# A change to a kernel

A Trainium2 kernel in raw Bass. Each change is traced through the code before it is run; then its result is given, and at the end why.

## The inputs

From the reference program:

~~~python
D_MODEL = 1024
BATCH = 1
SEQ = 256
DEPTH = 2
HEAD_DIM = 64
N_HEADS = D_MODEL // HEAD_DIM
A_HEADS = N_HEADS // 2
A_BRANCHES = ((128, 1), (512, 4), (2048, 16))
B_HEADS = N_HEADS - A_HEADS
B_Q_RANK = D_MODEL // 4
IDX_HEADS = 8
IDX_DIM = 32
TOPK_MAX = 256
C_HEADS = N_HEADS
C_KV_HEADS = C_HEADS // 8
C_WINDOW = 128
D_FF = 2816
NUM_BUCKETS = 32
MAX_DISTANCE = 2048
BLOCK = 128
EPS = 1e-6
N_EVEN = (DEPTH + 1) // 2
N_ODD = DEPTH // 2
A_W = A_HEADS * HEAD_DIM
B_W = B_HEADS * HEAD_DIM
EVEN_SIZES = (A_W, A_W, A_W, B_Q_RANK, B_W, B_W, IDX_DIM, IDX_HEADS)
EVEN_IN = sum(EVEN_SIZES)
ODD_SIZES = (C_HEADS * HEAD_DIM, C_KV_HEADS * HEAD_DIM, C_KV_HEADS * HEAD_DIM)
ODD_IN = sum(ODD_SIZES)
F32 = jnp.float32
GRID_W = 64
CTX_LEN = 256
NA_HEADS = 6
NA_WIN_R = 8
NA_WIN_C = 16
SG_GROUPS = 4
SG_CHUNK = 128
GQA_Q_HEADS = 6
GQA_KV_HEADS = 2
Q_BLOCK = 128
ROPE_THETA = 10000.0
D_A = NA_HEADS * HEAD_DIM
D_B = SG_GROUPS * HEAD_DIM
D_C = GQA_Q_HEADS * HEAD_DIM
def setup_inputs(seed=0):
    out = dict(first_inputs(seed))
    for name, value in second_inputs(seed + 1).items():
        if name != "x":
            out[name + "_2"] = value
    return out
def setup_inputs(seed=0):
    import zlib
    import numpy as np
    out = dict(_drawn_inputs(seed))
    spreads = {}
    factors = {'final_g': 2.779,
     'hyb_cq_g': 3.558,
     'swa_sinks': 4.459,
     'b_mod_2': 3.31,
     'rpb_2': 8.0,
     'b_s_2': 8.0,
     'g_sgu_2': 8.0,
     'g_q_2': 8.0,
     'g_k_2': 8.0,
     'g_out_2': 8.0}
    for name, (base, spread) in spreads.items():
        noise = np.random.default_rng([zlib.crc32(name.encode()), seed]).standard_normal(out[name].shape)
        drawn = base * np.exp(spread * noise) if base else spread * noise
        out[name] = jnp.asarray(drawn.astype(out[name].dtype))
    for name, factor in factors.items():
        out[name] = (out[name] * factor).astype(out[name].dtype)
    return out
~~~

## The kernel

This version passes the check below. Parts that the changes do not touch are left out, as marked.

~~~python
import math
from contextlib import ExitStack
import numpy as np
# ... lines 4 to 9 stand in the diff
P = 128
D = 1024
KT = D // P
S = 256
FF = 2816
FB = FF // P
HD = 64
# ... lines 17 to 19 left out
NEG = -1.0e30
TAKEN = -3.0e38
TOPK = 64
# ... lines 23 to 28 stand in the diff
             ("g_out", 16), ("ln1_g", 16), ("ln1_b", 16), ("ln2_g", 16), ("ln2_b", 16), ("cond", 16)]
VEC = {}
_at = 0
for _name, _n in VEC_PARTS:
    VEC[_name] = _at
# ... lines 34 to 49 left out
    half = np.arange(P) // HD
# ... lines 51 to 59 left out
    count = (dist <= 128).astype(int) + (dist % 4 == 0) + (dist % 16 == 0)
# ... lines 61 to 64 left out
    col = 63 - np.arange(P) % 64
# ... lines 66 to 85 left out
    def take(self, name, n):
        base = self.n.get(name, 0)
        self.n[name] = base + n
        return base
def tiles_cols(n):
    return -(-n // UC)
def build_program(nc, a):
# ... lines 93 to 98 stand in the diff
        def sem(name):
            if name not in sems:
                sems[name] = ctx.enter_context(nc.semaphore(name))
            return sems[name]
        X = sb("resid", [P, KT, 2 * S])
        N = sb("normed", [P, KT, 2 * S])
# ... lines 105 to 124 stand in the diff
        mean_bank = up[0]
        sum_bank = [stat[0], stat[1], up[1]]
        head_bank = [up[0], up[1], stat[0], stat[1]]
# ... lines 128 to 131 left out
        ident, ones = cst("ident"), cst("ones")
        eps = small[:, 0:1]
        sinks = small[:, 16:32]
        GQ = small[:, 32:34]
        WX = small[:, 40:56].rearrange("p (i h) -> p i h", i=2)
        CS = small[:, 64:80].rearrange("p (s k) -> p k s", s=2)
# ... lines 138 to 146 stand in the diff
        SEL = SC[:, 5120:5632].rearrange("p (i s) -> p i s", i=2)
        SCORE = SC[:, 5632:6144].rearrange("p (i s) -> p i s", i=2)
        RELU = [SC[:, i * 256:(i + 1) * 256] for i in range(2)]
        QI = SQ
        PJE = PJ[:, :, :].rearrange("p b (u t) -> p (b u) t", u=2)
# ... lines 152 to 165 stand in the diff
            nb = sum(len(g) for g in groups)
            st = dict(kind="norm", ln=kind == "ln", groups=groups, src=src, dst=dst, gain=gain, shift=shift,
                      ready=ready, centred=centred, nb=nb, sq=cnt.take("sq", nb), ss=cnt.take("ss", len(groups)),
# ... lines 169 to 174 left out
            st["out"] = cnt.take(st["out_sem"], nb)
            st["rstd_free"] = cnt.n["rms_out"] - (0 if st["ln"] else nb) if "rms_out" in cnt.n else 0
            stages.append(st)
# ... lines 178 to 196 stand in the diff
                job["out"] = (name, cnt.take(name, 1) + 1)
                if e[0] == "resid" and e[1] is not None:
                    job["scaled"] = cnt.take("alpha", 1) + 1
# ... lines 200 to 202 left out
        def other(kind, sizes, **kw):
            st = dict(kind=kind, **kw)
            for name, n in sizes.items():
                st[name] = cnt.take(name, n)
            stages.append(st)
            return st
# ... lines 209 to 212 left out
        def in_block(b, tok=0, n=S):
# ... lines 214 to 218 left out
        def feature_job(unit, off, m, dst, q, n=S, tok=0, src=None, kts=KT, kstep=UC):
# ... lines 220 to 224 left out
        def out_jobs(toks, gain):
            jobs = []
            for b in range(KT):
                for t in toks:
                    jobs.append(dict(unit=b // 3, off=(b % 3) * P, m=P, kts=KT, kstep=UC, tm=False, n=S,
# ... lines 230 to 236 stand in the diff
                    for i in range(2):
                        tiles.append((n, h, i))
            return other("attn", dict(att_s=len(tiles), att_m=len(tiles), att_e=len(tiles), att_n=len(tiles),
                                      att_t=len(tiles), att_c=len(tiles), att_o=2 * len(pairs),
                                      att_out=len(pairs), att_add=len(tiles)),
                         pairs=pairs, tiles=tiles, **kw)
        x_ready = [("load_x", 16), ("load_con", 32)]
        for layer in range(2):
# ... lines 245 to 248 left out
            if layer == 0:
# ... lines 250 to 281 left out
                for j in range(8):
                    mix = j < 4
                    pairs.append(dict(q=(lambda i, j=j: PJE[:, (j if j < 4 else 8 + j), i * P:(i + 1) * P]),
                                      k=(lambda h, i, j=j: PJE[:, 4 + j, 0:(i + 1) * P]),
# ... lines 286 to 292 stand in the diff
                for b in range(8):
                    jobs.append(feature_job(b // 3, (b % 3) * P, P, PJE[:, b, :], True))
# ... lines 295 to 299 left out
                for j in range(8):
                    pairs.append(dict(q=(lambda i, j=j: PJE[:, j, i * P:(i + 1) * P]),
                                      k=(lambda h, i: PJE[:, 8, 0:(i + 1) * P]),
                                      v=(lambda h, s: VTE[:, s, h * HD:(h + 1) * HD]),
# ... lines 304 to 321 stand in the diff
            toks = [0, S] if both else [0]
            T = len(toks) * S
            rx = norm("ln", [range(KT)], xs(0), ns(0), modv(layer, 1, 0), modv(layer, 0, 0),
# ... lines 325 to 401 left out
        landed = [sem(f"unit_landed{i}") for i in range(RING)]
        def unit_slot(n):
            return ring[n % RING]
        def wait_all(eng, pairs):
            for name, value in pairs:
# ... lines 407 to 413 stand in the diff
            m, n = job["m"], job["n"]
# ... lines 415 to 425 left out
        def gate_tmp(c):
            t = SC[:, (c % 2) * 512:(c % 2 + 1) * 512]
            return t.rearrange("p (i t) -> p i t", i=2)
# ... lines 429 to 458 stand in the diff
            sp.wait_ge(sem("store"), 16)
        @block.gpsimd
        def _(pool):
            pool.dma_start(X[:, :, 0:S], a["x"]).then_inc(sem("load_x"), 16)
            pool.dma_start(con[:, :], a["con"]).then_inc(sem("load_con"), 16)
            pool.dma_start(vec[:, :], a["vec"]).then_inc(sem("load_con"), 16)
            pool.dma_start(OH, a["onehot"]).then_inc(sem("load_oh"), 16)
            pool.dma_start(TB, a["table"]).then_inc(sem("load_oh"), 16)
            pool.dma_start(X[:, :, S:2 * S], a["ctx"]).then_inc(sem("load_ctx"), 16)
# ... lines 468 to 477 left out
            def add_mask(region, mask, shape, done):
                pool.tensor_tensor(region, region, mask.unsqueeze(1).to_broadcast(shape), ALU.add).then_inc(
                    sem(done), 1)
            pool.dma_start(BT[:, :, :], diagonal).then_inc(sem("bt0"), 16)
            pool.wait_ge(sem("bt0"), 16)
            pool.wait_ge(sem("load_con"), 32)
# ... lines 484 to 493 stand in the diff
                nd = 0
# ... lines 495 to 506 left out
        def _(pe):
            mm = nc.tensor.matmul
            def norm_stage(st):
                if st["ln"]:
# ... lines 511 to 513 left out
                    last.then_inc(sem("mean"), 1)
                n = 0
                for g, blocks in enumerate(st["groups"]):
                    for j, b in enumerate(blocks):
                        pe.wait_ge(sem("sq"), st["sq"] + n + 1)
                        last = mm(sum_bank[g][:, 0:S], ones, SQ[:, n, :],
                                  start=j == 0, stop=j == len(blocks) - 1, skip_group_check=True)
# ... lines 521 to 564 stand in the diff
                seen = set()
                for j, job in enumerate(jobs):
                    if job["slot"] not in seen:
                        seen.add(job["slot"])
                        pe.wait_ge(landed[job["slot"] % RING], 16 * (job["slot"] // RING + 1))
# ... lines 570 to 579 left out
                    last.then_inc(sem("unit_used" if job["last"] else "proj"), 1)
# ... lines 581 to 591 left out
            def attn_stage(st):
                pairs, tiles = st["pairs"], st["tiles"]
# ... lines 594 to 612 left out
                def values(t):
# ... lines 614 to 621 left out
                    for s in range(ks):
                        t0 = P if s >= pr["keys"](0) else 0
# ... lines 624 to 629 stand in the diff
                    if 0 <= t - 2 < nt:
# ... lines 631 to 636 stand in the diff
                for tb in range(T // P):
# ... lines 638 to 644 left out
            def rope_stage(st):
                for n, (b, s) in enumerate(st["items"]):
# ... lines 647 to 649 left out
                    mm(head_bank[n % 4][:, 0:S], cst("halves"), SQ[:, n, :], start=True,
                       stop=True, skip_group_check=True).then_inc(sem("r_ss"), 1)
                for n in range(4):
                    pe.wait_ge(sem("r_y"), st["r_y"] + n + 1)
# ... lines 654 to 669 stand in the diff
            run = dict(norm=norm_stage, ffn=ffn_stage, proj=proj_stage, index=index_stage, attn=attn_stage,
                       gate=gate_stage, rope=rope_stage, mod=mod_stage)
# ... lines 672 to 674 left out
        def _(act):
            fn = nc.scalar.activation
            steps = [0]
            def link(ins):
                steps[0] += 1
                ins.then_inc(sem("act_step"), 1)
                act.wait_ge(sem("act_step"), steps[0])
            def norm_stage(st):
                wait_all(act, st["ready"])
                n = 0
                for g, blocks in enumerate(st["groups"]):
                    for b in blocks:
                        if st["ln"]:
                            act.wait_ge(sem("cen"), st["cen"] + n + 1)
                            src = st["centred"](b)
                        else:
# ... lines 691 to 696 stand in the diff
                        act.wait_ge(sem("rms_out"), st["rstd_free"])
                    link(fn(RS[:, g, :], sum_bank[g][:, 0:S], ACT.Ln,
                            bias=eps, scale=1.0 / (len(blocks) * P)))
                    fn(RS[:, g, :], RS[:, g, :], ACT.Exp, scale=-0.5).then_inc(sem("rstd"), 1)
                if st["ln"]:
                    for b in range(st["nb"]):
# ... lines 703 to 717 stand in the diff
                        act.wait_ge(sem(job["done"][0]), job["done"][1])
                        evacuate(act, j, job, lambda d, s, f: fn(d, s, ACT.Copy, scale=f)).then_inc(
# ... lines 720 to 728 left out
            def attn_stage(st):
                pairs, tiles = st["pairs"], st["tiles"]
                def exps(t):
# ... lines 732 to 750 left out
                    last.then_inc(sem("att_e"), 1)
                def copies(t):
# ... lines 753 to 756 left out
                    if b >= 2 and i == 0:
# ... lines 758 to 769 stand in the diff
                chunks = gate_chunks(st)
                for c, z in enumerate(chunks):
                    if c >= 2:
                        act.wait_ge(sem("g_z"), st["g_z"] + c - 1)
                    fn(gate_tmp(c), z, ACT.Square).then_inc(sem("g_sq"), 1)
                    act.wait_ge(sem("g_w"), st["g_w"] + c + 1)
                    fn(gate_tmp(c), gate_tmp(c), ACT.Exp, scale=-GELU_C).then_inc(sem("g_e"), 1)
# ... lines 777 to 781 left out
            def rope_stage(st):
                for n, (b, s) in enumerate(st["items"]):
                    fn(SQ[:, n, :], PJ[:, b, s * S:(s + 1) * S], ACT.Square).then_inc(sem("r_sq"), 1)
                for n, (b, s) in enumerate(st["items"]):
                    act.wait_ge(sem("r_ss"), st["r_ss"] + n + 1)
                    link(fn(SQ[:, n, :], head_bank[n % 4][:, 0:S], ACT.Ln, bias=eps,
# ... lines 788 to 796 stand in the diff
                run[st["kind"]](st)
        @block.vector
        def _(dve):
            ve = nc.vector
            steps = [0]
            def link(ins):
                steps[0] += 1
                ins.then_inc(sem("dve_step"), 1)
                dve.wait_ge(sem("dve_step"), steps[0])
            def norm_stage(st):
                if st["ln"]:
                    wait_all(dve, st["ready"])
                    dve.wait_ge(sem("mean"), st["mean"] + 1)
# ... lines 810 to 815 stand in the diff
                    for b in blocks:
                        src = st["centred"](b) if st["ln"] else st["src"](b)
                        dst = st["centred"](b) if st["ln"] else st["dst"](b)
                        ve.scalar_tensor_tensor(out=dst, in0=src, scalar=st["gain"](b), in1=RS[:, g, :],
# ... lines 820 to 848 stand in the diff
                             st["resid"](b) if st["resid"] else 0.5, st["resid"] is not None, st["scaled"] + b + 1)
            def residual(x, y, gain, post, value):
                if post:
                    ve.tensor_scalar(x, x, ALPHA, None, ALU.mult).then_inc(sem("alpha"), 1)
                    dve.wait_ge(sem("alpha"), value)
                ve.scalar_tensor_tensor(out=x, in0=y, scalar=gain, in1=x, op0=ALU.mult, op1=ALU.add).then_inc(
# ... lines 855 to 859 left out
                    dve.wait_ge(sem(job["done"][0]), job["done"][1])
# ... lines 861 to 892 left out
                last.then_inc(sem("top"), 1)
            def attn_stage(st):
                pairs, tiles = st["pairs"], st["tiles"]
                wait_all(dve, st["ready"])
                dve.wait_ge(sem(st["bias_ready"][0]), st["bias_ready"][1])
# ... lines 898 to 978 left out
            def rope_stage(st):
# ... lines 980 to 995 left out
                for n, (b, s) in enumerate(st["items"][:-1]):
                    z = PJ[:, b, s * S:(s + 1) * S]
                    dve.wait_ge(sem("r_y"), st["r_y"] + n + 1)
                    if s == 0:
# ... lines 1000 to 1005 left out
                        ve.tensor_tensor(out, p, q, ALU.add).then_inc(sem("r_out"), 1)
# ... lines 1007 to 1028 stand in the diff
            run = dict(norm=norm_stage, ffn=ffn_stage, proj=proj_stage, index=index_stage, attn=attn_stage,
                       gate=gate_stage, rope=rope_stage, mod=mod_stage)
# ... lines 1031 to 1080 left out
    for name, value in arrays.items():
        value = np.ascontiguousarray(value)
# ... lines 1083 to 1090 left out
~~~

## The check

Each version is built for the chip and then run in the instruction-level simulator with its race detector on. The run must end, and the outputs must be finite and agree with the reference within bounds. A version can fail by a data race, a semaphore race, a deadlock, NaN or inf, wrong values, a read of memory that it has not written, or a refusal by the build. The simulator fills memory that was never written with NaN and refuses most reads of bytes that still belong to an earlier tile. The race detector takes semaphore waits and drains, with what follows from them, as order. Queue order serves between TensorE's matmuls and transposes, except in the row-tile case below; on another engine it does not order a compute instruction's write after an earlier compute instruction's read, whatever the distance. It also counts as data races, when nothing orders them, two engines on one PSUM bank and 32-partition quadrant, reads included; two matmuls from different row tiles of one tiling mode into one bank and quadrant; and two Pool instructions in which different Q7 cores both read or both write the same 16 partitions, the cores being counted from each operand's start partition. A wait on an engine's compute instruction covers its earlier compute instructions. Most reads of SBUF or PSUM bytes last written under another tensor's name are refused, padding included.

## Change 1, to the kernel above

~~~diff
--- before.py
+++ after.py
@@ -4,6 +4,7 @@
 import concourse.bass as bass
 from concourse import mybir
 F32 = mybir.dt.float32
+F32R = mybir.dt.float32r
 ALU = mybir.AluOpType
 ACT = mybir.ActivationFunctionType
 AX = mybir.AxisListType
@@ -23,6 +24,8 @@
 UC = 384
 UNIT = KT * UC
 RING = 4
+SPLIT = 4
+CHUNKS = 3 * FB
 IDX_SCALE = (32 ** -0.5) * (8 ** -0.5)
 GELU_C = 2.0 * math.sqrt(2.0 / math.pi)
 VEC_PARTS = [("norm_g", 48), ("final_g", 8), ("cq_g", 2), ("b_mod", 96), ("g_sgu", 4), ("g_q", 2), ("g_k", 2),
@@ -93,6 +96,8 @@
     with ExitStack() as ctx:
         def sb(name, shape):
             return ctx.enter_context(nc.sbuf_tensor(name, shape, F32))
+        def sb_r(name, shape):
+            return ctx.enter_context(nc.sbuf_tensor(name, shape, F32R))
         def bank(name):
             return ctx.enter_context(nc.psum_tensor(name, [P, 512], F32))
         sems = {}
@@ -105,20 +110,34 @@
         ring = [sb(f"unit{i}", [P, UNIT]) for i in range(RING)]
         SQ = sb("squares", [P, KT, S])
         RS = sb("rstd", [P, 3, S])
-        SC = sb("scratch", [P, 6144])
-        PJ = sb("proj", [P, 12, 2 * S])
-        VT = sb("values", [P, 4, 512])
-        ZV = sb("gate_v", [P, 4, 256])
         BT = sb("bias", [P, 16, 256])
         vec = sb("vec", [P, NVEC])
         con = sb("con", [P, NCONST])
         WS = sb("gate_w", [P, 2, 4, P])
         BS = sb("gate_b", [P, 2, 2, P])
-        MOD = sb("mod", [P, 2, 48, 2])
+        MOD = sb("mod", [P, 2, 2, 48])
+        ROWS = sb("mod_rows", [2, 2, UC])
+        MROW = sb("mod_blocks", [48, 4, P])
         small = sb("small", [P, 256])
-        OH = SC[0:32, 0:384]
-        TB = SC[0:32, 384:400]
-        ROW = SC[0:16, 512:896]
+        with ExitStack() as mixers:
+            def mixer_sb(name, shape):
+                return mixers.enter_context(nc.sbuf_tensor(name, shape, F32))
+            SC = mixer_sb("scratch", [P, 6144])
+            PJ = mixer_sb("proj", [P, 12, 2 * S])
+            VT = mixer_sb("values", [P, 4, 512])
+            ZV = mixer_sb("gate_v", [P, 4, 256])
+        WHI = [sb_r(f"w_hi{i}", [P, D]) for i in range(SPLIT)]
+        WLO = [sb_r(f"w_lo{i}", [P, D]) for i in range(SPLIT)]
+        NHI = sb_r("normed_hi", [P, KT, S])
+        NLO = sb_r("normed_lo", [P, KT, S])
+        GHI = [sb_r(f"hidden_hi{i}", [P, S]) for i in range(2)]
+        GLO = [sb_r(f"hidden_lo{i}", [P, S]) for i in range(2)]
+        fE = [sb(f"silu{i}", [P, S]) for i in range(2)]
+        fG = [sb(f"hidden{i}", [P, S]) for i in range(2)]
+        flat = BT[:, :, :].rearrange("p h s -> p (h s)")
+        OH = flat[0:32, 0:384]
+        TB = flat[0:32, 384:400]
+        ROW = flat[0:16, 512:896]
         acc = [bank(f"acc{i}") for i in range(4)]
         up = [bank(f"up{i}") for i in range(2)]
         stat = [bank(f"stat{i}") for i in range(2)]
@@ -138,9 +157,6 @@
         CTMP = small[:, 80:96]
         ATT = small[:, 96:96 + 24].rearrange("p (b n) -> p b n", b=3)
         LNS = small[:, 128:160].rearrange("p (t n) -> p t n", t=4)
-        fE = [SC[:, i * 256:(i + 1) * 256] for i in range(2)]
-        fG = [SC[:, 512 + i * 256:768 + i * 256] for i in range(2)]
-        fT = [SC[:, 1024 + i * 256:1280 + i * 256] for i in range(2)]
         aS = [SC[:, i * 512:(i + 1) * 512] for i in range(3)]
         aP = [SC[:, 1536 + i * 512:2048 + i * 512] for i in range(3)]
         aT = [SC[:, 3072 + i * 1024:4096 + i * 1024].rearrange("p (s t) -> p s t", s=4) for i in range(2)]
@@ -152,14 +168,24 @@
         VTE = VT[:, :, :].rearrange("p (i u) n -> p i (u n)", u=2)
         NAB = BT[:, 0:12, :].rearrange("p (i h) s -> p i h s", i=2)
         scratch_rows = nc.dram_tensor("bias_rows", (16, 384), F32).ap()
+        scratch_mod = nc.dram_tensor("mod_rows_dram", (2, 2, 6 * D), F32).ap()
         def rev(ap):
             return ap[:, ::-1]
+        def at_up(u, half):
+            return half if u == 0 else 3 * u - 1 + half
+        def at_down(d):
+            return min(4 + 3 * d, CHUNKS - 1)
         cnt = Count()
         stages = []
         loads = []
+        free = []
         def add_units(name, start, n):
             loads.append((a[name], start, n))
             return cnt.take("unit", n)
+        def by_tensor(n):
+            base = cnt.take("unit_used", n)
+            free.extend(("unit_used", base + j + 1) for j in range(n))
+            return base
         def src_wait(*pairs):
             return list(pairs)
         def norm(kind, groups, src, dst, gain, shift, ready, centred=None):
@@ -178,19 +204,24 @@
             return (st["out_sem"], st["out"] + nb)
         def ffn(units, tok, ready, resid):
             st = dict(kind="ffn", tok=tok, ready=ready, resid=resid, unit=add_units(*units, FB),
-                      up=cnt.take("up", FB), exp=cnt.take("ffn_exp", FB), gated=cnt.take("gated", FB),
+                      chunk=cnt.take("chunk_used", CHUNKS), hi=cnt.take("w_hi", CHUNKS),
+                      split=cnt.take("w_split", CHUNKS), n_hi=cnt.take("n_hi", KT), n_split=cnt.take("n_split", KT),
+                      act=cnt.take("hidden", FB), g_hi=cnt.take("hidden_hi", FB), exp=cnt.take("ffn_exp", FB), gated=cnt.take("gated", FB),
                       scaled=cnt.take("alpha", KT if resid else 0), res=cnt.take("resid", 8))
+            free.extend(("w_split", st["split"] + at_down(d) + 1) for d in range(FB))
+            stages[-1]["next_ffn"] = st
             stages.append(st)
             return ("resid", st["res"] + 8)
         def proj(jobs, units, ready):
             base = add_units(*units)
+            used = by_tensor(units[2])
             last = {}
             for j, job in enumerate(jobs):
                 last[job["unit"]] = j
             for j, job in enumerate(jobs):
                 job["slot"] = base + job["unit"]
                 job["last"] = last[job["unit"]] == j
-                job["done"] = ("unit_used", base + job["unit"] + 1) if job["last"] else \
+                job["done"] = ("unit_used", used + job["unit"] + 1) if job["last"] else \
                     ("proj", cnt.take("proj", 1) + 1)
                 e = job["evac"]
                 name = "resid" if e[0] == "resid" else {"act": "evac_act", "dve": "evac_dve"}[job["eng"]]
@@ -230,7 +261,12 @@
                                      dst=X[:, b, t:t + S], src=lambda k, t=t: N[:, k, t:t + S],
                                      evac=("resid", gain(b, t)), eng="dve"))
             return jobs
-        def attention(pairs, **kw):
+        def attention(pairs, mods=None, **kw):
+            if mods is not None:
+                kw.update(mods=mods, mod_unit=add_units("mod_units", 16 * mods, 16), mod_used=by_tensor(16),
+                          mod_row=cnt.take("mod_row", 16))
+            else:
+                kw.update(mods=None)
             tiles = []
             for n, pr in enumerate(pairs):
                 for h in range(2):
@@ -286,7 +322,7 @@
                                       v=(lambda h, s, j=j: VTE[:, s, (2 * j + h) * HD:(2 * j + h + 1) * HD]),
                                       bias=(lambda h, i, j=j: BT[:, 2 * j + h, (1 - i) * P:2 * P]),
                                       keys=lambda i: i + 1, sel=not mix, sink=None, dst=N[:, j, 0:S]))
-                at = attention(pairs, ready=[("top", st["top"] + 1)] + w, bias_ready=("bias0", 1))
+                at = attention(pairs, mods=0, ready=[("top", st["top"] + 1)] + w, bias_ready=("bias0", 1))
                 r = proj(out_jobs([0], lambda b, t: None), ("even_units", 9, 3), [("att_out", at["att_out"] + 8)])[0]
             else:
                 jobs = []
@@ -304,18 +340,17 @@
                                       bias=(lambda h, i, j=j: BT[:, 8 * h + j, (1 - i) * P:2 * P]),
                                       keys=lambda i: i + 1, sel=False,
                                       sink=(lambda h, j=j: sinks[:, 8 * h + j:8 * h + j + 1]), dst=N[:, j, 0:S]))
-                at = attention(pairs, ready=w, bias_ready=("bias1", 1))
+                at = attention(pairs, mods=1, ready=w, bias_ready=("bias1", 1))
                 r = proj(out_jobs([0], lambda b, t: None), ("swa_units", 4, 3), [("att_out", at["att_out"] + 8)])[0]
             first_att = at if layer == 0 else first_att
             second_att = at
             r = norm("rms", [range(KT)], xs(0), ns(0), ng(2), None, [r])
             r = ffn(("ffn_units", (2 * layer + 1) * FB), 0, [r], None)
         r = norm("rms", [range(KT)], xs(0), xs(0), lambda b: v("final_g", b), None, [r])
-        mod_unit = add_units("mod_units", 0, 32)
-        md = other("mod", dict(mod=2, cond=1), unit=mod_unit)
+        other("mod", dict(mod=2, mod_t=1))
         x_now, c_now = r, ("load_ctx", 16)
         def modv(layer, which, stream):
-            return lambda b: MOD[:, layer, which * 8 + b, stream:stream + 1]
+            return lambda b: MOD[:, layer, stream, which * 8 + b:which * 8 + b + 1]
         na_att = []
         for layer in range(2):
             both = layer == 0
@@ -407,7 +442,8 @@
                 eng.wait_ge(sem(name), value)
         for name in list(cnt.n) + ["load_x", "load_con", "load_ctx", "load_oh", "load_misc", "rows", "rows_sb",
                                    "rows_dram", "bt0", "bt1", "nab0", "nab1", "bias0", "bias1", "bias2",
-                                   "bias3", "store", "dve_step", "act_step", "unit_used", "setup", "cond_exp"]:
+                                   "bias3", "store", "dve_step", "act_step", "unit_used", "setup", "cond_exp", "cond",
+                                   "mod_stored", "mod_read"]:
             sem(name)
         def evacuate(eng, j, job, copy):
             bank_ = acc[j % 4]
@@ -429,30 +465,35 @@
         block = ctx.enter_context(nc.Block())
         @block.sync
         def _(sp):
+            def steady(n, trips):
+                if n < RING:
+                    return False
+                step = free[n][1] - free[n - RING][1]
+                return all(free[n - RING + RING * t + j] == (free[n - RING][0], free[n - RING + j][1] + step * t)
+                           for t in range(trips) for j in range(RING))
             n = 0
             for src, start, count in loads:
-                def load(slot, unit, used):
-                    if used is not None:
-                        sp.wait_ge(sem("unit_used"), used)
-                    sp.dma_start(ring[slot][:, :], src[unit]).then_inc(landed[slot], 16)
-                head = min(count, max(0, RING - n)) if n < RING else 0
-                for j in range(head):
-                    load((n + j) % RING, start + j, None)
-                left = count - head
-                trips = left // RING
-                if trips > 1:
-                    with sp.Fori(0, trips) as i:
-                        for j in range(RING):
-                            m = n + head + j
-                            sp.wait_ge(sem("unit_used"), i * RING + (m - RING + 1))
-                            sp.dma_start(ring[m % RING][:, :],
-                                         src[bass.ds(i * RING + (start + head + j), 1), :, :].rearrange(
-                                             "o p c -> (o p) c")).then_inc(landed[m % RING], 16)
-                    done = head + trips * RING
-                else:
-                    done = head
-                for j in range(done, count):
-                    load((n + j) % RING, start + j, n + j - RING + 1)
+                at = 0
+                while at < count:
+                    m = n + at
+                    trips = (count - at) // RING
+                    while trips > 1 and not steady(m, trips):
+                        trips -= 1
+                    if trips > 1:
+                        name = free[m - RING][0]
+                        step = free[m][1] - free[m - RING][1]
+                        with sp.Fori(0, trips) as i:
+                            for j in range(RING):
+                                sp.wait_ge(sem(name), i * step + free[m - RING + j][1])
+                                sp.dma_start(ring[(m + j) % RING][:, :],
+                                             src[bass.ds(i * RING + (start + at + j), 1), :, :].rearrange(
+                                                 "o p c -> (o p) c")).then_inc(landed[(m + j) % RING], 16)
+                        at += trips * RING
+                    else:
+                        if m >= RING:
+                            sp.wait_ge(sem(free[m - RING][0]), free[m - RING][1])
+                        sp.dma_start(ring[m % RING][:, :], src[start + at]).then_inc(landed[m % RING], 16)
+                        at += 1
                 n += count
             sp.wait_ge(sem(x_now[0]), x_now[1])
             sp.dma_start(a["out"], X[:, :, 0:S]).then_inc(sem("store"), 16)
@@ -484,10 +525,20 @@
             pool.tensor_tensor(BT[:, 0:8, :], BT[:, 0:8, :],
                                cst("mask_mix").unsqueeze(1).to_broadcast([P, 8, 256]), ALU.add)
             add_mask(BT[:, 8:16, :], cst("mask_causal"), [P, 8, 256], "bias0")
+            def mod_rows(st):
+                for u in range(16):
+                    pool.wait_ge(sem("mod_row"), st["mod_row"] + u + 1)
+                    pool.dma_start(scratch_mod[st["mods"], :, u * UC:(u + 1) * UC], ROWS[:, u % 2, :]).then_inc(
+                        sem("mod_stored"), 16)
+            mod_rows(first_att)
             pool.wait_ge(sem("att_m"), first_att["att_m"] + len(first_att["tiles"]))
             pool.dma_start(BT[:, :, :], diagonal).then_inc(sem("bt1"), 16)
             pool.wait_ge(sem("bt1"), 16)
             add_mask(BT[:, :, :], cst("mask_swa"), [P, 16, 256], "bias1")
+            mod_rows(second_att)
+            pool.wait_ge(sem("mod_stored"), 16 * 32)
+            pool.dma_start(MROW[:, :, :], bass.AP(scratch_mod.tensor, 0, [[P, 48], [6 * D, 4], [1, P]])).then_inc(
+                sem("mod_read"), 16)
             for layer in range(2):
                 before = second_att if layer == 0 else na_att[0]
                 pool.wait_ge(sem("att_m"), before["att_m"] + len(before["tiles"]))
@@ -521,44 +572,44 @@
                         n += 1
                     last.then_inc(sem("ss"), 1)
             def ffn_stage(st):
-                nb, tok = st["unit"], st["tok"]
-                def ffn_up(w, bank_, rest):
-                    for half in range(2):
-                        for k in range(KT):
-                            last = mm(bank_[:, half * S:(half + 1) * S],
-                                      w[:, half * D + k * P:half * D + (k + 1) * P],
-                                      N[:, k, tok:tok + S], start=k == 0 and half == 0, stop=k == KT - 1,
-                                      skip_group_check=True)
-                    last.then_inc(sem("up"), 1)
-                def ffn_down(w, g, first):
+                def parts(out, w, k, hi, lo, first, last):
+                    cols = slice(k * P, (k + 1) * P)
+                    mm(out, WHI[w][:, cols], hi, start=first, stop=False, skip_group_check=True)
+                    mm(out, WHI[w][:, cols], lo, start=False, stop=False, skip_group_check=True)
+                    return mm(out, WLO[w][:, cols], hi, start=False, stop=last, skip_group_check=True)
+                def ffn_up(at, u, half, wait):
+                    pe.wait_ge(sem("w_split"), wait(st["split"] + at + 1, 3))
+                    for k in range(KT):
+                        if u == 0 and half == 0:
+                            pe.wait_ge(sem("n_split"), st["n_split"] + k + 1)
+                        last = parts(up[u % 2][:, half * S:(half + 1) * S], at % SPLIT, k, NHI[:, k, :],
+                                     NLO[:, k, :], k == 0 and half == 0, k == KT - 1)
+                    last.then_inc(sem("chunk_used"), 1)
+                def ffn_down(at, d, first, wait):
+                    pe.wait_ge(sem("w_split"), wait(st["split"] + at + 1, 3))
+                    pe.wait_ge(sem("gated"), wait(st["gated"] + d + 1, 1))
                     for b in range(KT):
-                        last = mm(acc[b // 2][:, (b % 2) * S:(b % 2 + 1) * S],
-                                  w[:, 2 * D + b * P:2 * D + (b + 1) * P], g,
-                                  start=first and b % 2 == 0, stop=True, skip_group_check=True)
-                    last.then_inc(sem("unit_used"), 1)
-                def one(u, d):
-                    if u is not None:
-                        pe.wait_ge(landed[(nb + u) % RING], 16 * ((nb + u) // RING + 1))
-                        if u >= 2:
-                            pe.wait_ge(sem("gated"), st["gated"] + u - 1)
-                        ffn_up(unit_slot(nb + u), up[u % 2], None)
-                    if d is not None:
-                        pe.wait_ge(sem("gated"), st["gated"] + d + 1)
-                        ffn_down(unit_slot(nb + d), fG[d % 2], d == 0)
-                wait_all(pe, st["ready"])
-                one(0, None)
-                one(1, 0)
+                        last = parts(acc[b // 2][:, (b % 2) * S:(b % 2 + 1) * S], at % SPLIT, b, GHI[d % 2][:, :],
+                                     GLO[d % 2][:, :], first and b % 2 == 0, True)
+                    last.then_inc(sem("chunk_used"), 1)
+                def both(u, wait):
+                    if u >= 2:
+                        pe.wait_ge(sem("hidden"), wait(st["act"] + u - 1, 1))
+                    ffn_up(at_up(u, 0), u, 0, wait)
+                    ffn_up(at_up(u, 1), u, 1, wait)
+                def fixed(value, per):
+                    return value
+                both(0, fixed)
+                both(1, fixed)
+                ffn_down(at_down(0), 0, True, fixed)
                 trips = (FB - 2) // RING
                 with pe.Fori(0, trips) as i:
+                    def turning(value, per):
+                        return i * (RING * per) + value
                     for j in range(RING):
-                        u, d = 2 + j, 1 + j
-                        pe.wait_ge(landed[(nb + u) % RING], i * 16 + 16 * ((nb + u) // RING + 1))
-                        pe.wait_ge(sem("gated"), i * RING + (st["gated"] + u - 1))
-                        ffn_up(unit_slot(nb + u), up[u % 2], None)
-                        pe.wait_ge(sem("gated"), i * RING + (st["gated"] + d + 1))
-                        ffn_down(unit_slot(nb + d), fG[d % 2], False)
-                for d in range(1 + trips * RING, FB):
-                    one(d + 1 if d + 1 < FB else None, d)
+                        both(2 + j, turning)
+                        ffn_down(at_down(1 + j), 1 + j, False, turning)
+                ffn_down(at_down(FB - 1), FB - 1, False, fixed)
             def proj_stage(st):
                 wait_all(pe, st["ready"])
                 jobs = st["jobs"]
@@ -624,6 +675,20 @@
                         last = mm(o[:, t0:S], pr["v"](h, s), pT[:, s, t0:S], start=s == 0, stop=s == ks - 1,
                                   skip_group_check=True)
                     last.then_inc(sem("att_o"), 1)
+                def modulation(t):
+                    u, half = t // 2, t % 2
+                    n = st["mod_unit"] + u
+                    if half == 0:
+                        pe.wait_ge(landed[n % RING], 16 * (n // RING + 1))
+                        if u:
+                            pe.wait_ge(sem("mod_row"), st["mod_row"] + u)
+                    for k in range(4 * half, 4 * half + 4):
+                        last = mm(acc[3][0:2, 0:UC], CS[:, k, :], unit_slot(n)[:, k * UC:(k + 1) * UC],
+                                  start=k == 0, stop=k == KT - 1, skip_group_check=True)
+                    if half:
+                        last.then_inc(sem("unit_used"), 1)
+                if st["mods"] is not None:
+                    pe.wait_ge(sem("cond"), 1)
                 for t in range(nt + 3):
                     if t < nt:
                         scores(t)
@@ -631,6 +696,8 @@
                         turn(t - 2)
                     if 0 <= t - 3 < nt and tiles[t - 3][2] == 1:
                         values(t - 3)
+                    if st["mods"] is not None and t < nt:
+                        modulation(t)
             def gate_stage(st):
                 T, layer = st["T"], st["layer"]
                 pe.wait_ge(sem("load_misc"), 16 * 6)
@@ -654,16 +721,10 @@
                     mm(acc[n][:, 0:S], cst("swap"), SC[:, n * S:(n + 1) * S],
                        start=True, stop=True, skip_group_check=True).then_inc(sem("r_rot"), 1)
             def mod_stage(st):
-                pe.wait_ge(sem("cond"), st["cond"] + 1)
-                for u in range(32):
-                    n = st["unit"] + u
-                    pe.wait_ge(landed[n % RING], 16 * (n // RING + 1))
-                    for b in range(3):
-                        col = ((u % 16) * 3 + b) * 2
-                        for k in range(KT):
-                            last = mm(acc[u // 16][:, col:col + 2], unit_slot(n)[:, k * UC + b * P:k * UC + (b + 1) * P],
-                                      CS[:, k, :], start=k == 0, stop=k == KT - 1, skip_group_check=True)
-                    last.then_inc(sem("unit_used"), 1)
+                pe.wait_ge(sem("mod_read"), 16)
+                for n in range(4):
+                    last = nc.tensor.transpose(acc[0][:, n * 48:(n + 1) * 48], MROW[:, n, :], ident[0:48, 0:48])
+                last.then_inc(sem("mod_t"), 1)
             pe.wait_ge(sem("load_oh"), 32)
             mm(stat[1][0:16, 0:384], TB, OH, start=True, stop=True).then_inc(sem("rows"), 1)
             pe.wait_ge(sem("rows_sb"), 1)
@@ -691,6 +752,8 @@
                             src = st["src"](b)
                         fn(SQ[:, n, :], src, ACT.Square).then_inc(sem("sq"), 1)
                         n += 1
+                if "next_ffn" in st:
+                    ffn_ahead(st["next_ffn"])
                 for g, blocks in enumerate(st["groups"]):
                     act.wait_ge(sem("ss"), st["ss"] + g + 1)
                     if g == 0 and st["rstd_free"] > 0:
@@ -703,15 +766,46 @@
                         act.wait_ge(sem("scaled"), st["scaled"] + b + 1)
                         fn(st["dst"](b), st["centred"](b), ACT.Identity,
                            bias=st["shift"](b)).then_inc(sem("ln_out"), 1)
+            def fixed(value, per):
+                return value
+            def round_chunk(st, at, u, third, wait):
+                n = st["unit"] + u
+                act.wait_ge(landed[n % RING], wait(16 * (n // RING + 1), 16 / RING))
+                if at >= SPLIT:
+                    act.wait_ge(sem("chunk_used"), wait(st["chunk"] + at - SPLIT + 1, 3))
+                fn(WHI[at % SPLIT][:, :], unit_slot(n)[:, third * D:(third + 1) * D], ACT.Copy).then_inc(
+                    sem("w_hi"), 1)
+            def ffn_ahead(st):
+                round_chunk(st, 0, 0, 0, fixed)
+                round_chunk(st, 1, 0, 1, fixed)
             def ffn_stage(st):
-                for p in range(2):
-                    act.wait_ge(sem("up"), st["up"] + p + 1)
-                    fn(fE[p % 2], up[p % 2][:, 0:S], ACT.Exp, scale=-1.0).then_inc(sem("ffn_exp"), 1)
-                with act.Fori(0, (FB - 2) // 2) as i:
-                    for p in range(2):
-                        act.wait_ge(sem("up"), i * 2 + (st["up"] + p + 3))
-                        act.wait_ge(sem("gated"), i * 2 + (st["gated"] + p + 1))
-                        fn(fE[p % 2], up[p % 2][:, 0:S], ACT.Exp, scale=-1.0).then_inc(sem("ffn_exp"), 1)
+                for k in range(KT):
+                    act.wait_ge(sem(st["ready"][0][0]), st["ready"][0][1] - KT + k + 1)
+                    fn(NHI[:, k, :], N[:, k, st["tok"]:st["tok"] + S], ACT.Copy).then_inc(sem("n_hi"), 1)
+                round_chunk(st, at_up(1, 0), 1, 0, fixed)
+                round_chunk(st, at_up(1, 1), 1, 1, fixed)
+                def hidden(d, ahead, wait):
+                    act.wait_ge(sem("chunk_used"), wait(st["chunk"] + at_up(d, 1) + 1, 3))
+                    if d >= 2:
+                        act.wait_ge(sem("gated"), wait(st["gated"] + d - 1, 1))
+                    fn(fE[d % 2][:, :], up[d % 2][:, 0:S], ACT.Exp, scale=-1.0).then_inc(sem("ffn_exp"), 1)
+                    round_chunk(st, at_down(d), d, 2, wait)
+                    act.wait_ge(sem("hidden"), wait(st["act"] + d + 1, 1))
+                    if d >= 2:
+                        act.wait_ge(sem("chunk_used"), wait(st["chunk"] + at_down(d - 2) + 1, 3))
+                    fn(GHI[d % 2][:, :], fG[d % 2][:, :], ACT.Copy).then_inc(sem("hidden_hi"), 1)
+                    if ahead:
+                        round_chunk(st, at_up(d + 2, 0), d + 2, 0, wait)
+                        round_chunk(st, at_up(d + 2, 1), d + 2, 1, wait)
+                for d in range(4):
+                    hidden(d, True, fixed)
+                with act.Fori(0, (FB - 6) // RING) as i:
+                    def turning(value, per):
+                        return i * int(RING * per) + value
+                    for d in range(4, 4 + RING):
+                        hidden(d, True, turning)
+                for d in (FB - 2, FB - 1):
+                    hidden(d, False, fixed)
             def proj_stage(st):
                 for j, job in enumerate(st["jobs"]):
                     if job["eng"] == "act":
@@ -758,12 +852,19 @@
                         act.wait_ge(sem("att_o"), st["att_o"] + b - 1)
                     fn(aT[b % 2][:, 0:ks, i * P:(i + 1) * P][:, :, ::-1],
                        up[t % 2][:, 0:ks * P].rearrange("p (s t) -> p s t", t=P), ACT.Copy).then_inc(sem("att_c"), 1)
+                def modulation(u):
+                    act.wait_ge(sem("unit_used"), st["mod_used"] + u + 1)
+                    if st["mod_row"] + u >= 2:
+                        act.wait_ge(sem("mod_stored"), 16 * (st["mod_row"] + u - 1))
+                    fn(ROWS[:, u % 2, :], acc[3][0:2, 0:UC], ACT.Copy).then_inc(sem("mod_row"), 1)
                 nt = len(tiles)
                 for t in range(nt + 2):
                     if t < nt:
                         exps(t)
                     if 0 <= t - 2 < nt:
                         copies(t - 2)
+                    if st["mods"] is not None and t % 2 == 0 and t >= 2:
+                        modulation(t // 2 - 1)
             def gate_stage(st):
                 T = st["T"]
                 wait_all(act, st["ready"])
@@ -788,9 +889,11 @@
                             scale=1.0 / HD))
                     fn(SQ[:, n, :], SQ[:, n, :], ACT.Exp, scale=-0.5).then_inc(sem("r_rs"), 1)
             def mod_stage(st):
-                fn(CTMP, vec[:, VEC["cond"]:VEC["cond"] + 16], ACT.Exp, scale=-1.0).then_inc(sem("cond_exp"), 1)
+                pass
             nc.scalar.preload_act_table_set("natural_log_exp_and_others")
             act.wait_ge(sem("setup"), 1)
+            act.wait_ge(sem("load_con"), 32)
+            fn(CTMP, vec[:, VEC["cond"]:VEC["cond"] + 16], ACT.Exp, scale=-1.0).then_inc(sem("cond_exp"), 1)
             run = dict(norm=norm_stage, ffn=ffn_stage, proj=proj_stage, index=index_stage, attn=attn_stage,
                        gate=gate_stage, rope=rope_stage, mod=mod_stage)
             for st in stages:
@@ -810,6 +913,8 @@
                     for b in range(st["nb"]):
                         ve.scalar_tensor_tensor(out=st["centred"](b), in0=mean_bank[:, 0:S], scalar=-1.0 / (st["nb"] * P),
                                                 in1=st["src"](b), op0=ALU.mult, op1=ALU.add).then_inc(sem("cen"), 1)
+                if "next_ffn" in st:
+                    ffn_ahead(st["next_ffn"])
                 n = 0
                 for g, blocks in enumerate(st["groups"]):
                     dve.wait_ge(sem("rstd"), st["rstd"] + g + 1)
@@ -820,29 +925,53 @@
                                                 op0=ALU.mult, op1=ALU.mult).then_inc(
                             sem("scaled" if st["ln"] else "rms_out"), 1)
                         n += 1
+            def fixed(value, per):
+                return value
+            def rest_chunk(st, at, u, third, wait, last):
+                n = st["unit"] + u
+                dve.wait_ge(sem("w_hi"), wait(st["hi"] + at + 1, 3))
+                ve.tensor_tensor(WLO[at % SPLIT][:, :], unit_slot(n)[:, third * D:(third + 1) * D],
+                                 WHI[at % SPLIT][:, :].bitcast(F32), ALU.subtract).then_inc(sem("w_split"), 1)
+            def ffn_ahead(st):
+                rest_chunk(st, 0, 0, 0, fixed, False)
+                rest_chunk(st, 1, 0, 1, fixed, False)
             def ffn_stage(st):
                 tok = st["tok"]
-                def gate(p, value, wait_used):
-                    e, t, u = fE[p % 2], fT[p % 2], up[p % 2]
-                    dve.wait_ge(sem("ffn_exp"), value(st["exp"] + p + 1))
+                for k in range(KT):
+                    dve.wait_ge(sem("n_hi"), st["n_hi"] + k + 1)
+                    ve.tensor_tensor(NLO[:, k, :], N[:, k, tok:tok + S], NHI[:, k, :].bitcast(F32),
+                                     ALU.subtract).then_inc(sem("n_split"), 1)
+                rest_chunk(st, at_up(1, 0), 1, 0, fixed, False)
+                rest_chunk(st, at_up(1, 1), 1, 1, fixed, False)
+                base = steps[0]
+                def hidden(d, ahead, wait):
+                    e, g, u = fE[d % 2][:, :], fG[d % 2][:, :], up[d % 2]
+                    dve.wait_ge(sem("ffn_exp"), wait(st["exp"] + d + 1, 1))
                     ve.tensor_scalar(e, e, 1.0, None, ALU.add).then_inc(sem("dve_step"), 1)
-                    dve.wait_ge(sem("dve_step"), value3(value, steps[0] + 3 * p + 1))
+                    dve.wait_ge(sem("dve_step"), wait(base + 3 * d + 1, 3))
                     ve.reciprocal(e, e).then_inc(sem("dve_step"), 1)
-                    dve.wait_ge(sem("dve_step"), value3(value, steps[0] + 3 * p + 2))
-                    ve.tensor_tensor(t, e, u[:, 0:S], ALU.mult).then_inc(sem("dve_step"), 1)
-                    dve.wait_ge(sem("dve_step"), value3(value, steps[0] + 3 * p + 3))
-                    if wait_used:
-                        dve.wait_ge(sem("unit_used"), value(st["unit"] + p - 1))
-                    ve.tensor_tensor(fG[p % 2], t, u[:, S:2 * S], ALU.mult).then_inc(sem("gated"), 1)
-                def value3(value, const):
-                    return value(const, 3)
-                for p in range(2):
-                    gate(p, lambda c, per=1: c, False)
-                with dve.Fori(0, (FB - 2) // 2) as i:
-                    for p in range(2, 4):
-                        gate(p, lambda c, per=1: i * (2 * per) + c, True)
+                    dve.wait_ge(sem("dve_step"), wait(base + 3 * d + 2, 3))
+                    ve.tensor_tensor(e, e, u[:, 0:S], ALU.mult).then_inc(sem("dve_step"), 1)
+                    dve.wait_ge(sem("dve_step"), wait(base + 3 * d + 3, 3))
+                    ve.tensor_tensor(g, e, u[:, S:2 * S], ALU.mult).then_inc(sem("hidden"), 1)
+                    rest_chunk(st, at_down(d), d, 2, wait, True)
+                    dve.wait_ge(sem("hidden_hi"), wait(st["g_hi"] + d + 1, 1))
+                    ve.tensor_tensor(GLO[d % 2][:, :], g, GHI[d % 2][:, :].bitcast(F32), ALU.subtract).then_inc(
+                        sem("gated"), 1)
+                    if ahead:
+                        rest_chunk(st, at_up(d + 2, 0), d + 2, 0, wait, False)
+                        rest_chunk(st, at_up(d + 2, 1), d + 2, 1, wait, False)
+                for d in range(4):
+                    hidden(d, True, fixed)
+                with dve.Fori(0, (FB - 6) // RING) as i:
+                    def turning(value, per):
+                        return i * (RING * per) + value
+                    for d in range(4, 4 + RING):
+                        hidden(d, True, turning)
+                for d in (FB - 2, FB - 1):
+                    hidden(d, False, fixed)
                 steps[0] += 3 * FB
-                dve.wait_ge(sem("unit_used"), st["unit"] + FB)
+                dve.wait_ge(sem("chunk_used"), st["chunk"] + CHUNKS)
                 for b in range(KT):
                     x = X[:, b, tok:tok + S]
                     residual(x, acc[b // 2][:, (b % 2) * S:(b % 2 + 1) * S],
@@ -1007,22 +1136,22 @@
                     else:
                         ve.tensor_copy(tiles3(z)[:, :, ::-1], tiles3(SQ[:, n, :])).then_inc(sem("r_out"), 1)
             def mod_stage(st):
-                dve.wait_ge(sem("cond_exp"), 1)
-                link(ve.tensor_scalar(CTMP, CTMP, 1.0, None, ALU.add))
-                link(ve.reciprocal(CTMP, CTMP))
-                ve.tensor_tensor(small[:, 64:80], CTMP, vec[:, VEC["cond"]:VEC["cond"] + 16], ALU.mult).then_inc(
-                    sem("cond"), 1)
+                dve.wait_ge(sem("mod_t"), 1)
                 for layer in range(2):
-                    dve.wait_ge(sem("unit_used"), st["unit"] + 16 * (layer + 1))
+                    m = MOD[:, layer, :, :]
                     b = vec[:, VEC["b_mod"] + layer * 48:VEC["b_mod"] + (layer + 1) * 48]
-                    link(ve.tensor_tensor(MOD[:, layer, :, :], acc[layer][:, 0:96].rearrange("p (n s) -> p n s", s=2),
-                                          b.unsqueeze(2).to_broadcast([P, 48, 2]), ALU.add))
-                    link(ve.tensor_scalar(MOD[:, layer, 8:16, :], MOD[:, layer, 8:16, :], 1.0, None, ALU.add))
-                    ve.tensor_scalar(MOD[:, layer, 32:40, :], MOD[:, layer, 32:40, :], 1.0, None,
-                                     ALU.add).then_inc(sem("mod"), 1)
+                    rows = acc[0][:, layer * 96:(layer + 1) * 96].rearrange("p (s n) -> p s n", s=2)
+                    link(ve.tensor_tensor(m, rows, b.unsqueeze(1).to_broadcast([P, 2, 48]), ALU.add))
+                    link(ve.tensor_scalar(m[:, :, 8:16], m[:, :, 8:16], 1.0, None, ALU.add))
+                    ve.tensor_scalar(m[:, :, 32:40], m[:, :, 32:40], 1.0, None, ALU.add).then_inc(sem("mod"), 1)
             ve.memset(eps, EPS).then_inc(sem("setup"), 1)
             dve.wait_ge(sem("load_con"), 32)
             ve.tensor_scalar(GQ, vec[:, VEC["g_q"]:VEC["g_q"] + 2], QSCALE, None, ALU.mult)
+            dve.wait_ge(sem("cond_exp"), 1)
+            link(ve.tensor_scalar(CTMP, CTMP, 1.0, None, ALU.add))
+            link(ve.reciprocal(CTMP, CTMP))
+            ve.tensor_tensor(small[:, 64:80], CTMP, vec[:, VEC["cond"]:VEC["cond"] + 16], ALU.mult).then_inc(
+                sem("cond"), 1)
             dve.wait_ge(sem("rows"), 1)
             ve.tensor_copy(ROW, stat[1][0:16, 0:384]).then_inc(sem("rows_sb"), 1)
             dve.wait_ge(sem("rows_dram"), 16)
~~~

### Trace

1. Hunks in order.
 - Header: `F32R`, `SPLIT = 4`, `CHUNKS = 66`.
 - Buffers: SC, PJ, VT and ZV go into an inner `mixers` stack that closes. WHI, WLO, NHI, NLO, GHI, GLO, fE and fG are allocated after it. MOD is re-laid out; ROWS and MROW are new; OH, TB and ROW move into BT.
 - Bookkeeping: `free`, `by_tensor`, `at_up`, `at_down`, and the ffn counters.
 - Modulation moves into the first two attentions, through acc[3], ROWS, DRAM `scratch_mod` and MROW. Its semaphores are `mod_row`, `mod_stored`, `mod_read` and `mod_t`.
 - Sync queue: the ring loads wait on `free`.
 - Pool: `mod_rows` is added twice, then the MROW read.
 - PE, ACT and DVE: split ffn in three products, `ffn_ahead` in the norms, modulation in attention, new mod stage, cond computation at the start.

2. Space. The mixers take 24576 + 24576 + 8192 + 4096 = 61440 bytes per partition. The new ffn buffers take 16384 + 16384 + 8192 + 8192 + 4 × 2048 = 57344, which fits where the mixers stood. Outside that region ROWS adds 3072 and MROW 2048. Growth is small.

3. Does the overlap race? `ffn_ahead` in ACT writes WHI[0], over SC, only after the Squares of the norm, and `wait_all(act, st["ready"])` makes those follow the residual. That follows the out projection, which follows the attention. In the other direction DVE ends the ffn with `chunk_used ≥ chunk + CHUNKS` before the residual, so later PJ writes follow all PE reads. Every ffn buffer is written under its own name before it is read. Whether `centred` lies in SC is in left-out lines.

4. Chunk order. `at_up` gives 0,1; 2,3; 5,6; 8,9; … 62,63. `at_down` gives 4, 7, 10, …, 61, 64, then min(67, 65) = 65. PE runs both(0), both(1), down(0), five trips of four (u = 2..21, d = 1..20), then down(21), which is 0..65 in order. A trip is 12 chunks, so `at % SPLIT` stays constant, and `turning(…, 3)` adds 12.
 ACT rounds 0,1 | 2,3 | 4,5,6 | 7,8,9 | …: four fixed, four trips of four (d = 4..19), then d = 20, 21 without ahead. The order is the same. The landed wait uses `16 / RING` = 4.0, and `int(RING * per)` makes 16 per trip, right for four units over four slots.

5. Slot reuse in the ffn. Chunk 4 on ACT waits for chunk_used ≥ chunk + 1. PE's chunk 0 had waited for w_split, so DVE's read of WHI[0] is done too. WLO is written after w_hi, hence after the same chunk_used. `up[u % 2]` is overwritten after `hidden ≥ act + u - 1`, when DVE has finished both products of d = u - 2, and ACT's Exp was before them. GHI waits for down(d - 2); GLO follows hidden_hi. fG[d % 2] is rewritten after ffn_exp for d, and ACT issued that Exp after `gated` for d - 2. These close.

6. Is the fp32r use legal? WHI, NHI and GHI are written by ACT Copy into fp32r tensors, WLO, NLO and GLO by DVE subtract into fp32r. Both operands of every product are fp32r, 128 by 256 into fp32 PSUM. Each output stays in one bank: two 256-column halves, with the start flag only on the first. The Trainium skill says such a first flag clears the bank's bits and the later half overwrites, which is what is wanted.

7. Ring loads. `free` grows with `add_units` in each printed caller. For an ffn the values rise by 3 per unit, the last by 1. `steady` compares each later trip with the first, so the odd last value drops that trip out of the loop. w_split for the down chunk of a unit is its last reader, and ACT's read came before it. Closed.

8. Deadlock in attention with modulation? There are 8 × 2 × 2 = 32 tiles, so 16 units. PE at t = 2 issues scores(2) and turn(0), and only then waits for mod_row ≥ 1. ACT issues modulation(0) at t = 2 after exps(2) and copies(0), which need only those. Last, PE finishes u = 15 at t = 31 and ACT takes it at t = 32. No cycle shows in printed lines. Whether the left-out attention lines use acc[3] cannot be seen.

9. The mod stage. The MROW view [[P,48],[6D,4],[1,P]] has 48 × 128 = 6144 = 6D, so it is row-exact; index n is layer × 2 + stream, matching `(s n)`. The transposes write acc[0] after the final norm on PE, whose squares follow DVE's residual reads of acc[0]. Closed. The `cond` computation waits for cond_exp, and ACT waits for load_con first.

10. ROWS reuse. ACT writes ROWS[:, u % 2, :]:
 `if st["mod_row"] + u >= 2: act.wait_ge(sem("mod_stored"), 16 * (st["mod_row"] + u - 1))`.
 Pool: `pool.wait_ge(sem("mod_row"), st["mod_row"] + u + 1)`, then a DMA with `.then_inc(sem("mod_stored"), 16)`, with no wait on the earlier DMA.
 Trip u = 0: ACT writes slot 0, mod_row = 1, Pool issues DMA 0. Trip u = 1: 1 ≥ 2 is false, so ACT writes slot 1 with no wait, mod_row = 2, Pool issues DMA 1. Nothing orders DMA 1 after the completion of DMA 0. Trip u = 2: ACT waits for mod_stored ≥ 16, meant as "DMA 0 has finished reading slot 0".

11. Can another increment meet that wait? DMA 1 also adds 16 to the same semaphore, and it may be in flight before ACT reaches u = 2, so 16 can come from DMA 1 alone, or from shares of both. The Trainium skill says on DMA that two DMAs in flight sharing one semaphore let such a wait pass before the earlier one has landed, and that DMAs on one queue complete in no fixed order. Does the tile work between u = 1 and u = 2 help? It takes time but waits for no mod_stored value, so it gives no order.

12. A middle trip: u = 9 waits for 128, DMAs 0..7; DMA 8 was issued at mod_row = 9, so the sum can be met by DMA 8 with DMA 7 still open. Second attention, u = 0: 16 + 0 ≥ 2, wait 16 × 15 = 240. Only the last, `16 * 32`, counts all DMAs. By contrast `landed` has one semaphore per slot, and load_con and load_oh are waited at their full sums in printed lines.

13. Weighing. The ffn split, ring and mod layout close on printed lines. The wait on `mod_stored` is ambiguous from u = 2 of the first attention, before any split ffn result matters. The overwrite of ROWS slot 0 under DMA 0 is the data side of the same fault, but the detector should name the wait first. The remaining uncertainty is whether it takes the two Pool DMAs as ordered, and the left-out lines. The forecast is a semaphore race on mod_stored.

Verdict before the run: it fails with a semaphore race (chance of passing: 22 in 100).

### Result

The version failed with a semaphore race.

~~~text
SemaphoreRace: Activation (I-8043) waits for semaphore $183 mod_stored >= 16, which can be met by Pool (I-685) (incremented it to 16) and also by Pool (I-687) (incremented it to 32): on hardware the wait may pass after either.
~~~

## Trying a fix

Steps 10 and 11 found it: Activation's I-8043 is the `mod_stored` >= 16 wait at `u = 2`, while Pool's I-685 and I-687 are the unordered stores of rows 0 and 1. Ordering the stores inside `mod_rows` cures every such wait in both attentions.

~~~diff
--- before.py
+++ after.py
@@ -531,4 +531,5 @@
                     pool.dma_start(scratch_mod[st["mods"], :, u * UC:(u + 1) * UC], ROWS[:, u % 2, :]).then_inc(
                         sem("mod_stored"), 16)
+                    pool.wait_ge(sem("mod_stored"), 16 * (st["mod_row"] + u + 1))
             mod_rows(first_att)
             pool.wait_ge(sem("att_m"), first_att["att_m"] + len(first_att["tiles"]))
~~~

Each store is now issued after all earlier stores have landed, so every increment that ACT does not count follows those it does count. Pool's new values run from 16 to 512 and match the DMAs issued, and Pool waits only for its own DMA, so no cycle arises. No space is added. The remaining risk is a second fault in left-out lines, such as `centred` lying in SC or another use of acc[3]. Chance of passing: 77 in 100.

The patched version passed the check.

The pass confirms the cause, and the added wait cures the fault. It gives more order than needed: two stores from different `ROWS` slots can no longer be in flight together. ACT may still fill one slot while the other drains, so the double buffer stays. Pool's later wait for `16 * 32` is now redundant. The patched version was not run on a chip.

## Why change 1 failed

The deciding rule is the Trainium skill's, on DMA: two DMAs in flight on one semaphore let a wait pass before the earlier one has landed. An uncounted increment is safe if ordered after the wait or after the increments counted. Before the change, DVE took the modulation from PSUM straight into `MOD`, so no store needed such a wait.

A chip could be harmed: ACT may overwrite a row still being read, giving wrong modulation values (not run). The skill reports the early pass as observed on trn2.

The trace in hindsight. The forecast before the run was right. Step 11 decided it by asking whether another increment could meet the wait; step 10 had set up its numbers. Recounted, step 12's sums also hold. Step 13's remark that the fault comes before any split ffn result matters is not shown by printed lines: the printed ffn of each layer takes its units from `(2 * layer + 1) * FB`, which suggests an earlier ffn in the left-out lines before the attention. The verdict does not rest on it.

Steps 3 and 8 left the place of `centred` and the attention's use of `acc[3]` to left-out lines. The failure does not settle them, but the patched version keeps those lines and passes, so the check finds no fault there. The failure settles that the checker does not take the two Pool DMAs as ordered. The slot overwrite named in step 13 is the same fault's data side, and the patched version lacks it.

To carry over. When a change double-buffers a tile that DMAs fill or drain, check whether a wait meant for the older DMA counts on a semaphore that the newer DMA also raises without being ordered after that wait or after the increments it counts; one semaphore per slot, or a wait for each DMA before the next is issued, removes the ambiguity.
